# A change to a kernel

A Trainium2 kernel in Tile for eight cores. Each change is traced through the code before it is run; then its result is given, and at the end why.

## The inputs

From the reference program:

~~~python
D_MODEL = 1024
BATCH = 1
SEQ = 1024
DEPTH = 2
CHUNK = 64
HEAD_DIM = 64
A_Q_HEADS = 8
A_KV_HEADS = 2
A_WINDOW = 128
A_WINDOW_CHUNKS = A_WINDOW // CHUNK
B_HEADS = 8
SB_BLOCK = 128
C_HEADS = 16
C_LEFT_CHUNKS = 8
C_REL_CLIP = 256
C_REL_SIZE = (CHUNK - 1) + C_REL_CLIP + 1
T5_BUCKETS = 32
T5_MAX_DIST = 128
N_GROUPS = 4
EXPERTS_PER_GROUP = 8
N_EXPERTS = N_GROUPS * EXPERTS_PER_GROUP
D_EXPERT = 512
MOE_TOP_K = 2
MOE_BLOCK = 128
DEEPNORM_ALPHA = (2 * DEPTH) ** 0.25
DEEPNORM_BETA = (8 * DEPTH) ** -0.25
LN_EPS = 1e-5
NEG_INF = -1e30
N_EVEN = (DEPTH + 1) // 2
N_ODD = DEPTH // 2
A_Q_W = A_Q_HEADS * HEAD_DIM
A_KV_W = A_KV_HEADS * HEAD_DIM
B_W = B_HEADS * HEAD_DIM
AB_SPLIT_SIZES = (A_Q_W, A_KV_W, A_KV_W, B_W, B_W, B_W)
AB_IN = sum(AB_SPLIT_SIZES)
AB_OUT = A_Q_W + B_W
C_W = C_HEADS * HEAD_DIM
kernel_name = "hybrid_swa_stickbreak_chunkattn_hmoe"
_drawn_inputs = setup_float32
def setup_float32(seed: int = 0) -> dict:
    key = jax.random.key(0)
    ks = jax.random.split(key, 18)
    f32 = jnp.float32
    nrm = lambda k, shape, sc: jax.random.normal(k, shape, f32) * sc
    return {
        "x": nrm(ks[0], (BATCH, SEQ, D_MODEL), 1.0),
        "ab_w_in": nrm(ks[1], (N_EVEN, D_MODEL, AB_IN), D_MODEL ** -0.5),
        "ab_w_out": nrm(ks[2], (N_EVEN, AB_OUT, D_MODEL), AB_OUT ** -0.5 * DEEPNORM_BETA),
        "ab_sinks": nrm(ks[3], (N_EVEN, A_Q_HEADS), 0.5),
        "t5_bias": nrm(ks[4], (T5_BUCKETS, A_Q_HEADS), 0.5),
        "c_w_in": nrm(ks[5], (N_ODD, D_MODEL, 3 * C_W), D_MODEL ** -0.5),
        "c_w_out": nrm(ks[6], (N_ODD, C_W, D_MODEL), C_W ** -0.5 * DEEPNORM_BETA),
        "c_rel_bias": nrm(ks[7], (N_ODD, C_HEADS, C_REL_SIZE), 0.5),
        "ln_gain": 1.0 + nrm(ks[8], (DEPTH, 2, D_MODEL), 0.02),
        "ln_bias": nrm(ks[9], (DEPTH, 2, D_MODEL), 0.02),
        "moe_w_group": nrm(ks[10], (DEPTH, D_MODEL, N_GROUPS), D_MODEL ** -0.5),
        "moe_b_group": nrm(ks[11], (DEPTH, N_GROUPS), 0.01),
        "moe_w_router": nrm(ks[12], (DEPTH, N_GROUPS, D_MODEL, EXPERTS_PER_GROUP), D_MODEL ** -0.5),
        "moe_b_router": nrm(ks[13], (DEPTH, N_GROUPS, EXPERTS_PER_GROUP), 0.01),
        "moe_w_gate": nrm(ks[14], (DEPTH, N_EXPERTS, D_MODEL, D_EXPERT), D_MODEL ** -0.5),
        "moe_w_up": nrm(ks[15], (DEPTH, N_EXPERTS, D_MODEL, D_EXPERT), D_MODEL ** -0.5),
        "moe_w_down": nrm(ks[16], (DEPTH, N_EXPERTS, D_EXPERT, D_MODEL), D_EXPERT ** -0.5 * DEEPNORM_BETA),
    }
def setup_float32(seed=0):
    import zlib
    import numpy as np
    out = dict(_drawn_inputs(seed))
    spreads = {}
    factors = {'ab_sinks': 25.416,
     'c_rel_bias': 2.957,
     'moe_b_group': 17.033,
     'moe_b_router': 7.258,
     't5_bias': 2.956}
    for name, (base, spread) in spreads.items():
        noise = np.random.default_rng([zlib.crc32(name.encode()), seed]).standard_normal(out[name].shape)
        drawn = base * np.exp(spread * noise) if base else spread * noise
        out[name] = jnp.asarray(drawn.astype(out[name].dtype))
    for name, factor in factors.items():
        out[name] = (out[name] * factor).astype(out[name].dtype)
    return out
def setup_inputs():
    return {k: jnp.asarray(v).astype(jnp.bfloat16) for k, v in setup_float32(0).items()}
~~~

## The kernel

This version passes the check below. Parts that the changes do not touch are left out, as marked.

~~~python
import numpy as np
import ml_dtypes
import concourse.bass as bass
import concourse.tile as tile
from concourse import mybir
from concourse.libnrt import (
    TRN2_NUM_CORES_PER_NODE as NODE,
    PhysicalAddress,
    get_dma_mask_from_physical,
    logical_to_physical_core_id,
)
from concourse.kernels.custom_comms.mesh import (
    tile_mesh_alltoall_device,
    tile_mesh_einops_device,
)
ACT = mybir.ActivationFunctionType
ALU = mybir.AluOpType
AX = mybir.AxisListType
BF = mybir.dt.bfloat16
F32 = mybir.dt.float32
F16 = mybir.dt.float16
U32 = mybir.dt.uint32
RG = [list(range(8))]
NEG = -1e30
ALPHA = float((2 * 2) ** 0.25)
EPS = 1e-5
IA = 1.0 / ALPHA
C = 24
NE = 4
M = NE * C
def input_shard_spec():
    return {}
def _t5_bucket(rel):
    nb, max_exact = 16, 8
    ret = np.where(rel > 0, nb, 0)
    n = np.abs(rel)
    nf = np.maximum(n, 1).astype(np.float32)
    large = max_exact + (
        np.log(nf / np.float32(max_exact)) / np.float32(np.log(128 / max_exact)) * np.float32(nb - max_exact)
    ).astype(np.int32)
    large = np.minimum(large, nb - 1)
    return ret + np.where(n < max_exact, n, large)
def _constants():
    p = np.arange(128)
    ident = np.eye(128)
    tri = -(p[:, None] >= p[None, :]).astype(np.float32)
    nones = -np.ones((128, 128))
    upper = (p[:, None] < p[None, :]).astype(np.float32)
    anti = (p[:, None] + p[None, :] == 127).astype(np.float32)
    onehot = np.zeros((128, 384))
    r = np.arange(383)
    onehot[_t5_bucket(r - 255), r] = 1.0
    return np.concatenate([ident, tri, nones, upper, anti, onehot], axis=1).astype(ml_dtypes.bfloat16)
def kernel(tc, ins, outs):
    nc = tc.nc
# ... lines 56 to 58 left out
    def enter(guard):
        obj = guard.__enter__()
        ctx.append(guard)
        return obj
    const = enter(tc.sbuf_pool(name="const", bufs=1))
    wpool = enter(tc.sbuf_pool(name="wpool", bufs=2))
    pools = [wpool, wpool]
    keep = enter(tc.sbuf_pool(name="keep", bufs=1))
    psum1 = enter(tc.psum_pool(name="psum1", bufs=2))
    wide = [None]
    def open_wide(name):
        wide[0] = tc.psum_pool(name=name, bufs=1)
        return wide[0].__enter__()
    def close_wide():
        wide[0].__exit__(None, None, None)
    psum = [open_wide("wide0")]
    def pbank(shape, dtype=F32, name="pbank"):
        return psum1.tile(shape, dtype, name=name, tag="b1", bufs=2)
    def pbig(shape, dtype=F32, name="pbig"):
        return psum[0].tile(shape, dtype, name=name, tag="big", bufs=3)
    def after(inst, *others):
        for o in others:
            tc.add_manual_dep(
                inst.ins,
                o.ins.name,
                mybir.DependencyInfo(mybir.DependencyClass.Sync, mybir.DependencyReason.DATA),
                reason="bulk loads behind the small ones",
            )
    def act_set(name, pin=True):
        ins_ = nc.scalar.preload_act_table_set(name)
        if pin:
            tc.keep_in_program_order(ins_)
        return ins_
    def warm(n, scratch=None):
        if scratch is None:
            scratch = pbank([128, 512], name="warm")[:]
        for _ in range(n):
            nc.tensor.matmul(scratch, lhsT=zero[:, 0:128], rhs=zero[:], start=True, stop=True, skip_group_check=True)
    zero = const.tile([128, 512], BF, name="zero")
# ... lines 98 to 100 left out
    fence = []
    def evac(dst, src, scale=None):
        flip[0] ^= 1
        if flip[0]:
            if scale is None:
                nc.vector.tensor_copy(dst, src)
            else:
                nc.vector.tensor_scalar_mul(dst, src, scale)
        elif scale is None:
            nc.scalar.copy(dst, src)
        else:
            nc.scalar.mul(dst, src, scale)
    cst = const.tile([128, 1024], BF, name="cst")
    table = nc.inline_tensor(_constants(), name="cst_table")
    def load_constants(lo, hi):
        nc.sync.dma_start(out=cst[:, lo:hi], in_=table[:, lo:hi])
    load_constants(0, 128)
    ident, tri, nones, upper, anti = (cst[:, i * 128 : (i + 1) * 128] for i in range(5))
    oh5 = cst[0:32, 640 : 640 + 383]
    dram = enter(tc.tile_pool(name="dram", bufs=1, space=bass.MemoryType.DRAM))
    ph0 = tc.sbuf_pool(name="ph0", bufs=1)
    p0 = ph0.__enter__()
    wo = p0.tile([128, 8, 1024], BF, name="wo")
    qkA = p0.tile([64, 8, 2, 128], BF, name="qkA")
    qkB = p0.tile([128, 8, 2, 128], BF, name="qkB")
    v = p0.tile([128, 8, 128], BF, name="v")
    yT = p0.tile([128, 1024], BF, name="yT")
    outer0 = p0
    ph0a = tc.sbuf_pool(name="ph0a", bufs=1)
    p0 = ph0a.__enter__()
    xT = p0.tile([128, 8, 128], BF, name="xT")
    sendA = p0.tile([64, 8, 2, 128], BF, name="sendA")
    sendB = p0.tile([128, 8, 2, 128], BF, name="sendB")
    sendV = p0.tile([128, 8, 128], BF, name="sendV")
    w_ab = ins["ab_w_in"][0].rearrange("(t p) n -> p t n", p=128)
    t5c = const.tile([32, 1], BF, name="t5c")
    nc.scalar.dma_start(out=t5c[:], in_=ins["t5_bias"][:, bass.ds(pid, 1)])
    sink = const.tile([128, 1], BF, name="sink")
    nc.scalar.dma_start(out=sink[:], in_=ins["ab_sinks"][0:1, bass.ds(pid, 1)].partition_broadcast(128))
    xown = const.tile([128, 1024], BF, name="xown")
    nc.sync.dma_start(out=xown[:], in_=x_in[0, bass.ds(pid * 128, 128), :])
    def load_wab(name, lo, n):
        t = p0.tile([128, 8, n], BF, name=name)
        nc.sync.dma_start(out=t[:], in_=w_ab[:, :, lo : lo + n])
        return t
# ... lines 146 to 150 left out
    w_qa = p0.tile([128, 8, 512], BF, name="w_qa")
    rel = const.tile([128, 2, 3], BF, name="rel")
    nc.vector.memset(rel[64:128, :, 2], 0.0)
    for h in range(2):
        for kt in range(3):
            n = 128 if kt < 2 else 64
            nc.gpsimd.dma_start(
                out=rel[0:n, h, kt : kt + 1],
                in_=ins["c_rel_bias"][0, bass.ds(pid * 2 + h, 1), kt * 128 : kt * 128 + n].rearrange("o n -> n o"),
            )
    def before(block):
        nc.gpsimd.affine_select(
            out=block, in_=block, pattern=[[1, 128]], compare_op=ALU.is_gt, fill=0.0, base=0, channel_multiplier=-1
        )
    t5b = const.tile([32, 128], BF, name="t5b")
    nc.gpsimd.tensor_copy(t5b[:], t5c[:].to_broadcast([32, 128]))
    sinkf = const.tile([128, 1], F32, name="sinkf")
    nc.gpsimd.tensor_copy(sinkf[:], sink[:])
    wr = const.tile([128, 2, 8, 40], BF, name="wr")
    rb = const.tile([1, 2, 40], BF, name="rb")
    ones1 = const.tile([1, 128], BF, name="ones1")
# ... lines 172 to 190 left out
    nhalf = const.tile([128, 1], F32, name="nhalf")
    nc.vector.memset(nhalf[:], -0.5)
    iota = const.tile([128, 8 * M], F16, name="iota")
# ... lines 194 to 196 left out
    def load_ln(l, *behind, names=("ln_gain", "ln_bias")):
        for nm in names:
            lnt[nm] = keep.tile([128, 2, 1024], BF, name=nm)
            dma = nc.sync.dma_start(
                out=lnt[nm][:].rearrange("p k n -> p (k n)"),
                in_=ins[nm][l : l + 1].rearrange("o k n -> o (k n)").partition_broadcast(128),
            )
            after(dma, *behind)
    last_load = []
    def expert_weights(nm, l, e):
        return ins[nm][l, bass.ds(e, 1)].rearrange("o (t p) f -> p (o t) f", p=128)
    def load_weights(l, experts, *behind, parts=3):
        tiles = []
        last_load.clear()
        for e in experts:
            g = pools[e // 2].tile([128, 8, 512], BF, name="wg", tag="wg")
            u = pools[e // 2].tile([128, 8, 512], BF, name="wu", tag="wu")
            d = pools[e // 2].tile([128, 4, 1024], BF, name="wd", tag="wd")
            tiles.append((g, u, d))
            load_parts(l, e, tiles[-1], (0, 1, 2)[:parts], *behind)
        return tiles
    def load_parts(l, e, tiles, which, *behind):
        for k in which:
            nm = ("moe_w_gate", "moe_w_up", "moe_w_down")[k]
            dma = nc.sync.dma_start(out=tiles[k][:], in_=expert_weights(nm, l, e * 8 + pid))
            after(dma, *behind)
            last_load.append(dma)
    def load_wc(j, *behind):
        tag = ("wg", "wu", "wd")[j % 3]
        t = wpool.tile([128, 4, 1024] if tag == "wd" else [128, 8, 512], BF, name=tag, tag=tag)
        view = t[:].rearrange("p a b -> p (a b)").rearrange("p (t n) -> p t n", n=512)
        col = (1024, 1536, 0, 512, 2048, 2560)[j]
        dma = nc.sync.dma_start(out=view, in_=w_c[:, :, col : col + 512])
        after(dma, *behind)
        last_load.append(dma)
        wc1.append(view)
    def toeplitz(name, vec, width, n):
        buf = dram.tile([128, width], BF, name=name + "_d")
        nc.sync.dma_start(out=buf[:], in_=vec)
        res = const.tile([128, n], BF, name=name)
        b = buf[:]
        src = bass.AP(b.tensor, b.offset + 127, [[width - 1, 128], [1, n]])
        fence.append(nc.sync.dma_start(out=res[:], in_=src))
        return res
    qdone = [None]
    def transposed_heads(w, cols, dst, which, scale=None, ps=None):
        if ps is None:
            ps = pbank([128, 4, 128], name="heads")
        for j in range(cols // 128):
            for d in range(8):
                nc.tensor.matmul(
                    ps[:, j, :], lhsT=w[:, d, j * 128 : (j + 1) * 128], rhs=xT[:, d, :], start=d == 0, stop=d == 7
                )
        out_ = dst.rearrange("p (j o) k t -> p o j k t", o=2)
        done = []
        for o in range(2):
            a, b = out_[:, o, :, which], ps[64 * o : 64 * o + 64]
            if o == 0:
                if scale is None:
                    done.append(nc.scalar.copy(a, b))
                else:
                    done.append(nc.scalar.mul(a, b, scale))
            elif scale is None:
                done.append(nc.vector.tensor_copy(a, b))
            else:
                done.append(nc.vector.tensor_scalar_mul(a, b, scale))
        return done
    def project_kva():
        psk, psv = (pbig([128, 1024], name=n)[:, 0:128] for n in ("ka", "va"))
        for d in range(8):
            nc.tensor.matmul(psk, lhsT=w_kva[:, d, 0:128], rhs=xT[:, d, :], start=d == 0, stop=d == 7)
        for d in range(8):
            nc.tensor.matmul(psv, lhsT=xT[:, d, :], rhs=w_kva[:, d, 128:256], start=d == 0, stop=d == 7)
        for h in range(2):
# ... lines 271 to 273 left out
            )
            nc.scalar.copy(
                sendV[:, four, 0:64], psv[:, 64 * h : 64 * h + 64].unsqueeze(1).to_broadcast([128, 4, 64])
            )
    def project_vb():
        ps = pbank([128, 8, 64], name="vb")
        for d in range(8):
            nc.tensor.matmul(
                ps[:].rearrange("p s n -> p (s n)"), lhsT=xT[:, d, :], rhs=w_vb[:, d, :], start=d == 0, stop=d == 7
            )
        nc.vector.tensor_copy(sendV[:, :, 64:128], ps[:])
    def bias_a():
        pv = pbig([128, 1024], name="pv")[:, 0:383]
        nc.tensor.matmul(pv, lhsT=t5b[:], rhs=oh5, start=True, stop=True)
        vec5 = p0.tile([128, 383], BF, name="vec5")
        nc.vector.tensor_copy(vec5[:], pv)
        biasA = toeplitz("biasA", vec5[:], 383, 256)
        return biasA
# ... lines 292 to 295 left out
    relb = keep.tile([128, 2, 3, 128], BF, name="relb")
    def bias_vectors():
        after(nc.gpsimd.tensor_copy(relb[:], rel[:].unsqueeze(3).to_broadcast([128, 2, 3, 128])), weighed[0])
    def bias_c():
        for h in range(2):
            vecc = keep.tile([128, 767], BF, name=f"vecc{h}")
            pv2 = pbank([128, 320])
            for kt in range(3):
                n = 128 if kt < 2 else 64
                r0 = 702 - 128 * kt - (n - 1) - 383
                nc.tensor.matmul(
# ... lines 307 to 312 left out
    with tc.manual_schedule(engines={mybir.EngineType.PE, mybir.EngineType.DVE, mybir.EngineType.Activation}):
        warm(7)
        pt = pbank([128, 8, 128], BF, name="pt")
        for d in range(8):
            nc.tensor.transpose(pt[:, d, :], xown[:, d * 128 : (d + 1) * 128], ident)
        nc.vector.tensor_copy(xT[:], pt[:])
        warm(8, pbig([128, 1024], name="warm")[:, 0:512])
        transposed_heads(w_kb, 512, sendB[64:128], 1)
        warm(6, pbig([128, 1024], name="warm")[:, 0:512])
        sent = transposed_heads(w_qb, 512, sendB[64:128], 0, 0.125)
        tile_mesh_alltoall_device(
# ... lines 324 to 329 left out
        after(nc.sync.dma_start(out=w_qa[:], in_=w_ab[:, :, 0:512]), *sent)
        project_kva()
        act_set("softplus", False)
        biasA = bias_a()
        warm(5, pbig([128, 1024], name="warm")[:, 0:512])
        project_vb()
        tile_mesh_alltoall_device(tc, v[:], sendV[:], replica_groups=RG, stream="v")
    weights = []
    def load_wo(k, *behind):
        dma = nc.sync.dma_start(
            out=wo[64 * k : 64 * k + 64, :, :],
            in_=ins["ab_w_out"][0, 512 * k : 512 * k + 512, :].rearrange("(r p) n -> p r n", p=64),
        )
        after(dma, *behind)
    def load_rest(*behind):
        load_wo(1, *behind)
        load_router(0, *behind)
        weights.extend(load_weights(0, (0,), *behind, parts=2))
    ph0b = tc.sbuf_pool(name="ph0b", bufs=1)
    p0 = ph0b.__enter__()
    zs = []
    def slot_of(kb):
        return 1 + (kb + 1) % 2 if weighing and kb > 2 else kb % 3
    weighing = []
    def scores_b(kb, between=()):
        W = 1024 - 128 * kb
        while len(zs) < 3:
            zs.append(pbig([128, 1024], name=f"z{len(zs)}"))
        z = zs[slot_of(kb)]
        pieces = [(a, min(512, W - a)) for a in range(0, W, 512)]
# ... lines 360 to 376 left out
    def b_softplus(kb, between=()):
        W = 1024 - 128 * kb
        scores_b(kb, between)
        z = zs[slot_of(kb)]
        s = p0.tile([128, W], BF, name=f"sp{kb}")
# ... lines 382 to 384 left out
        if kb < 7:
            tail = p0.tile([128, W - 128], BF, name=f"tail{kb}")
# ... lines 387 to 390 left out
    def b_weights(kb):
        W = 1024 - 128 * kb
# ... lines 393 to 411 left out
        w = p0.tile([128, W], BF, name=f"wB{kb}")
# ... lines 413 to 429 left out
    mx = p0.tile([128, 8], F32, name="mx")
    nmx = p0.tile([128, 8], F32, name="nmx")
    sums = p0.tile([128, 8], F32, name="sums")
    esk = p0.tile([128, 8], F32, name="esk")
    pA = p0.tile([128, 8, 256], BF, name="pA")
    def a_scores(ps, i, j):
        lo = 0 if i else 128
        nc.tensor.matmul(
            ps[:, j, lo:256],
            lhsT=qkA[:, i, 0, :],
            rhs=qkA[:, i - 1 + lo // 128 : i + 1, 1, :],
            start=j == 0,
            stop=j == 1,
            skip_group_check=True,
        )
    def a_bias(ps, i2):
        sA = p0.tile([128, 2, 256], F32, name="sA", tag="sA", bufs=3)
        s2 = slice(2 * i2, 2 * i2 + 2)
        for j in range(2):
            i = 2 * i2 + j
            lo = 0 if i else 128
            if i == 0:
                nc.gpsimd.memset(sA[:, 0, 0:128], NEG)
# ... lines 453 to 458 left out
    def a_exp(ps, i2):
# ... lines 460 to 466 left out
        nc.vector.tensor_add(sums[:, s2], sums[:, s2], esk[:, s2])
        nc.vector.reciprocal(sums[:, s2], sums[:, s2])
        for j in range(2):
            i = 2 * i2 + j
            nc.vector.tensor_scalar_mul(pA[:, i, :], pA[:, i, :], sums[:, i : i + 1])
    def a_transpose(i4):
        pt = pbank([128, 4, 2, 128], BF, name="ptA")
        for j in range(4):
            i = 4 * i4 + j
            for k in range(2):
                nc.tensor.transpose(pt[:, j, k, :], pA[:, i, k * 128 : (k + 1) * 128], ident)
        ptS = p0.tile([128, 4, 2, 128], BF, name="ptS", tag="ptS", bufs=2)
        nc.vector.tensor_copy(ptS[:], pt[:])
        return ptS
    def a_values(i4, ptS):
        po = pbank([128, 512], name="poA")
        for j in range(4):
            i = 4 * i4 + j
            dst = po[0:64, j * 128 : (j + 1) * 128]
            if i > 0:
                nc.tensor.matmul(dst, lhsT=v[:, i - 1, 0:64], rhs=ptS[:, j, 0, :], start=True, stop=False)
            nc.tensor.matmul(dst, lhsT=v[:, i, 0:64], rhs=ptS[:, j, 1, :], start=i == 0, stop=True)
        nc.vector.tensor_scalar_mul(yT[0:64, i4 * 512 : (i4 + 1) * 512], po[0:64, :], IA)
    def a_pair(i2):
        ps = pbank([128, 2, 256], name="psA")
        return ps, [lambda z, j=j: a_scores(ps, 2 * i2 + j, j) for j in range(2)]
    with tc.manual_schedule(engines={mybir.EngineType.PE, mybir.EngineType.Activation}):
        ps = pbank([128, 4, 128], name="heads")
        for kb in range(7, -1, -1):
            b_softplus(kb)
            if 2 <= kb <= 4:
                warm(1, ps[:].rearrange("p j t -> p (j t)"))
            if kb == 4:
                load_wo(0, *softplus0)
# ... lines 501 to 515 left out
        def a_begin(i2):
            ps, parts = a_pair(i2)
            for f in parts:
                f(None)
            if i2 == 0:
                for rows, cols in ((slice(0, 64), slice(0, 64)), (slice(0, 64), slice(192, 256)), (slice(64, 128), slice(0, 128))):
                    after(nc.vector.memset(biasA[rows, cols], NEG), *softplus0)
            sA.append(a_bias(ps, i2))
# ... lines 524 to 558 left out
    def a2a_and_project(y, wo_tile, resid):
        yR = keep.tile([128, 8, 128], BF, name="yR")
        tile_mesh_alltoall_device(
            tc, yR[:], y[:].rearrange("p (s f) -> p s f", s=8), replica_groups=RG
        )
        mix = []
        with tc.manual_schedule(engines={mybir.EngineType.PE}):
            scratch = pbig([128, 1024], name="warm")[:, 0:512]
            for _ in range(6):
                sending[0] = nc.tensor.matmul(
                    scratch, lhsT=zero[:, 0:128], rhs=y[:, 512:1024], start=True, stop=True, skip_group_check=True
                )
            if not biasC:
                bias_c()
            for h in range(2):
                m = pbank([128, 512], name="mix")
                cols = slice(h * 512, (h + 1) * 512)
                nc.tensor.matmul(m[:], lhsT=ident, rhs=resid[:, cols], start=True, stop=False)
                for r in range(8):
                    mm = nc.tensor.matmul(m[:], lhsT=yR[:, r, :], rhs=wo_tile[:, r, cols], start=False, stop=r == 7)
                    projected[0] = mm
                mix.append(m)
            warm(8, pbig([128, 1024], name="warm")[:, 0:512])
        return mix
    def layer_norm(mix, li):
        gain, shift = lnt["ln_gain"][:, li % 2, :], lnt["ln_bias"][:, li % 2, :]
        stats = keep.tile([128, 2, 6], F32, name="ln_st")
        for h in range(2):
            nc.vector.bn_stats(stats[:, h, :], mix[h][:])
        mv = keep.tile([128, 2], F32, name="ln_mv")
        nc.vector.bn_aggr(mv[:], stats[:])
        rstd = keep.tile([128, 1], F32, name="ln_rs")
        nc.vector.tensor_scalar_add(rstd[:], mv[:, 1:2], EPS / (ALPHA * ALPHA))
        nc.gpsimd.tensor_tensor(rstd[:], rstd[:], nhalf[:], op=ALU.pow)
        tmp = keep.tile([128, 1024], F32, name="ln_t")
        yb = keep.tile([128, 1024], BF, name="ln_b", bufs=2)
# ... lines 595 to 600 left out
    def transpose_tokens(pool, yb, name):
        yt = pool.tile([128, 8, 128], BF, name=name)
        for h in range(2):
            pt = pbank([128, 4, 128], BF, name="ptT")
            for d in range(4):
                o = (4 * h + d) * 128
                nc.tensor.transpose(pt[:, d, :], yb[:, o : o + 128], ident)
            if h == 0:
                nc.scalar.copy(yt[:, 0:4, :], pt[:])
            else:
                nc.vector.tensor_copy(yt[:, 4:8, :], pt[:])
        return yt
    slot0 = const.tile([128, 32], F32, name="slot0")
# ... lines 614 to 617 left out
    def overflow(pool, l, xb, xt, wt, idx, wts2, V2, cnt):
        I32 = mybir.dt.int32
        g, u, dn = wt
        cmax = pool.tile([1, 1], F32, name="cmax")
        nc.vector.reduce_max(out=cmax[:], in_=cnt[0:1].rearrange("p s e -> p (s e)"), axis=AX.X)
        cmi = pool.tile([1, 1], I32, name="cmi")
        nc.vector.tensor_copy(cmi[:], cmax[:])
        top = nc.values_load(cmi[0:1, 0:1], min_val=0, max_val=128, skip_runtime_bounds_check_because="a count of 128 tokens")
        with tc.If(top > C, preferred_fallthrough_block=False):
            over = pool.tile([128, 32], F32, name="over")
            nc.vector.tensor_sub(over[:], V2[:], slot0[:])
            nc.vector.tensor_scalar(over[:], over[:], float(C), None, op0=ALU.is_ge)
            wov = pool.tile([128, 34], F32, name="wov")
            junk2 = pool.tile([128, 32], F32, name="junk2")
# ... lines 632 to 640 left out
            extra = pool.tile([128, 1024], F32, name="extra")
            nc.vector.tensor_copy(extra[:], xb[:])
            hO = pool.tile([128, 4, 128], BF, name="hO")
            sgO = pool.tile([128, 128], BF, name="sgO")
            left = pool.tile([1, 34], I32, name="left")
            nc.vector.memset(left[:], 0)
            nc.vector.tensor_copy(left[0:1, 0:32].rearrange("p (e s) -> p s e", e=NE), cnt[0:1])
            with tc.For_i(0, 32, 1) as ex:
# ... lines 649 to 651 left out
                with tc.If(held > C, preferred_fallthrough_block=False):
                    for dst, nm in ((g, "moe_w_gate"), (u, "moe_w_up"), (dn, "moe_w_down")):
                        nc.sync.dma_start(out=dst[:], in_=expert_weights(nm, l, ex))
                    for m in range(4):
                        pgo = pbank([128, 2, 128], name="pgo")
                        for k, wk in enumerate((g, u)):
                            for d in range(8):
# ... lines 659 to 667 left out
                    for h in range(2):
                        c = slice(h * 512, (h + 1) * 512)
                        poo = pbank([128, 512], name="poo")
                        for m in range(4):
                            nc.tensor.matmul(poo[:], lhsT=hO[:, m, :], rhs=dn[:, m, c], start=m == 0, stop=m == 3)
# ... lines 673 to 675 left out
                wsh = pool.tile([128, 33], F32, name="wsh")
                nc.vector.tensor_copy(wsh[:], wov[:, 1:34])
                nc.vector.tensor_copy(wov[:, 0:33], wsh[:])
                lsh = pool.tile([1, 33], I32, name="lsh")
# ... lines 680 to 682 left out
    def moe(pool, l, xb, wts):
        half = 4 * M
        xs = [pool.tile([128, 8, half], BF, name=f"xs{k}") for k in range(2)]
        xr = [pool.tile([128, 8, half], BF, name=f"xr{k}") for k in range(2)]
        cnt = pool.tile([16, 8, NE], BF, name="cnt")
        cnr = pool.tile([16, 8, NE], BF, name="cnr")
        P = pool.tile([128, 8 * M], BF, name="P")
        P2 = pool.tile([128, 8 * M], BF, name="P2")
        Ps = pool.tile([128, 8 * M], BF, name="Ps")
        g8 = pool.tile([128, 8], F32, name="g8")
        pen = pool.tile([128, 4], F32, name="pen")
        em = pool.tile([128, 4, 8], F32, name="em")
        t8 = pool.tile([128, 8], F32, name="t8")
        ti = pool.tile([128, 8], U32, name="ti")
        E = pool.tile([128, 32], BF, name="E")
        idx = pool.tile([128, 2], F32, name="idx")
        V = pool.tile([128, 32], F32, name="V")
        V2 = pool.tile([128, 32], F32, name="V2")
        slot = pool.tile([128, 2], F32, name="slot")
        junk = pool.tile([128, 2, 32], F32, name="junk")
        ngm = pool.tile([128, 2], F32, name="ngm")
        gs = pool.tile([128, 1], F32, name="gs")
        ge = pool.tile([128, 4], F32, name="ge")
        e1 = pool.tile([128, 1], F32, name="e1")
        wts2 = pool.tile([128, 2], F32, name="wts2")
        den = pool.tile([128, 1], F32, name="den")
        V_ = nc.vector
        with tc.manual_schedule(
            engines={mybir.EngineType.PE, mybir.EngineType.DVE, mybir.EngineType.Activation}
        ):
            xt = transpose_tokens(pool, xb, "x1T")
            pl = pbank([128, 40])
            nc.tensor.matmul(pl[:], lhsT=ones1[:], rhs=rb[:, l, :], start=True, stop=False)
            for d in range(8):
                nc.tensor.matmul(pl[:], lhsT=xt[:, d, :], rhs=wr[:, l, d, :], start=False, stop=d == 7)
            scratch = pbig([128, 1024], name="warm")[:, 0:512]
            warm(3, scratch)
            V_.max(g8[:], pl[:, 0:8])
            V_.tensor_scalar(pen[:], pl[:, 0:4], g8[:, 0:1], NEG, op0=ALU.is_lt, op1=ALU.mult)
# ... lines 722 to 726 left out
            V_.tensor_scalar(E[:], emf, t8[:, 1:2], None, op0=ALU.is_ge)
            pp = pbank([128, 64])
            nc.tensor.matmul(pp[:, 0:32], lhsT=upper, rhs=E[:], start=True, stop=True, skip_group_check=True)
            nc.tensor.matmul(pp[:, 32:64], lhsT=nones, rhs=E[:], start=True, stop=True, skip_group_check=True)
            warm(8, scratch)
            V_.max_index(ti[:], t8[:], emf)
            V_.tensor_copy(idx[:], ti[:, 0:2])
# ... lines 734 to 751 left out
            for d in range(8):
                pg = pbig([128, 1024], name="pg")
                for a, n in ((0, 512), (512, 8 * M - 512)):
                    hot = (P, P2) if d == 0 else (Ps,)
                    for one in hot:
                        nc.tensor.matmul(
# ... lines 758 to 762 left out
                        )
                dst = xs[d // 4][:, :, d % 4 * M : (d % 4 + 1) * M]
                src = pg[:, 0 : 8 * M].rearrange("p (s m) -> p s m", s=8)
                if d == 7:
                    packed = nc.scalar.copy(dst[:, 0:5], src[:, 0:5])
                    V_.tensor_copy(dst[:, 5:8], src[:, 5:8])
                elif d % 2 == 0:
                    nc.scalar.copy(dst, src)
                else:
                    V_.tensor_copy(dst, src)
                if d % 4 == 3:
                    tile_mesh_alltoall_device(
# ... lines 775 to 783 left out
            V_.tensor_scalar(den[:], e1[:], 1.0, gs[:], op0=ALU.add, op1=ALU.mult)
            V_.reciprocal(den[:], den[:])
            V_.tensor_scalar_mul(wts2[:, 0:1], den[:], IA)
            V_.tensor_mul(wts2[:, 1:2], wts2[:, 0:1], e1[:])
# ... lines 788 to 790 left out
            Po = pool.tile([128, 8 * M], BF, name="Po")
# ... lines 792 to 797 left out
            most = pool.tile([1, NE], F32, name="most")
            nc.vector.reduce_max(out=most[:], in_=cnr[0:1].rearrange("p s e -> p e s"), axis=AX.X)
            rows_i = pool.tile([1, NE], mybir.dt.int32, name="rows_i")
            nc.vector.tensor_scalar(rows_i[:], most[:], float(C), 1.0, op0=ALU.min, op1=ALU.max)
            PT = pool.tile([128, 2, NE, 128], BF, name="PT")
            pt = pbank([128, 2, NE, 128], BF, name="ptP")
            for k, rows in ((0, 128), (1, 64)):
                for e in range(NE):
                    nc.tensor.transpose(pt[0:rows, k, e, :], parts[k][:, e * rows : (e + 1) * rows], ident)
            nc.scalar.copy(PT[:, 0], pt[:, 0])
            nc.scalar.copy(PT[0:64, 1], pt[0:64, 1])
        rec = [pool.tile([128, NE, 1024], BF, name="rec0"), pool.tile([64, NE, 1024], BF, name="rec1")]
        hTs = {}
        acc3 = []
        def gate_up(e, m2):
            g, u, dn = wts[e]
            if m2 == 0:
                hTs[e] = pool.tile([128, 4, 8 * C], BF, name="hT", tag="hT", bufs=2)
# ... lines 816 to 834 left out
            sg = pool.tile([128, 2, 8, C], BF, name="sg", tag="sg", bufs=2)
            nc.scalar.activation(sg[:], pgt, ACT.Silu)
            for lo, n in ((0, 16), (16, 8)):
                for mm in range(2):
                    nc.vector.tensor_mul(
                        hT[:, 2 * m2 + mm, 8 * lo : 8 * (lo + n)].rearrange("p (s k) -> p s k", s=8),
                        sg[:, mm, :, lo : lo + n],
                        put[:, mm, :, lo : lo + n],
                    )
        def send(e, k, ob):
            tile_mesh_einops_device(
                tc,
                rec[k][:, e, :],
                ob[:],
                rearrange="R (S k) d -> S (R k) d",
                sizes={"S": 8},
                replica_groups=RG,
                stream=f"back{e % 2}{k}",
            )
        def down(e):
            dn, hT = wts[e][2], hTs[e]
            po = acc3[2]
            for h in range(2):
                for m in range(4):
                    nc.tensor.matmul(
                        po[:, h * 512 : (h + 1) * 512],
                        lhsT=hT[:, m, 0:128],
                        rhs=dn[:, m, h * 512 : (h + 1) * 512],
                        start=m == 0,
                        stop=m == 3,
                    )
            ob = pool.tile([128, 1024], BF, name="ob", tag="ob", bufs=2)
            nc.vector.tensor_copy(ob[:, 0:512], po[:, 0:512])
            nc.scalar.copy(ob[:, 512:1024], po[:, 512:1024])
            send(e, 0, ob)
            po2 = pbank([128, 512], name="po2")
            for m in range(4):
                for h in range(2):
                    nc.tensor.matmul(
                        po2[64 * h : 64 * h + 64, :],
                        lhsT=hT[:, m, 128:192],
                        rhs=dn[:, m, h * 512 : (h + 1) * 512],
                        start=m == 0,
                        stop=m == 3,
                        skip_group_check=True,
                    )
            ob2 = pool.tile([64, 1024], BF, name="ob2", tag="ob2", bufs=2)
            nc.vector.tensor_copy(ob2[:, 0:512], po2[0:64, :])
            nc.scalar.copy(ob2[:, 512:1024], po2[64:128, :])
            send(e, 1, ob2)
        n_e = []
        for e in range(NE):
            n_e.append(
                nc.values_load(
                    rows_i[0:1, e : e + 1], engines=[mybir.EngineType.PE], min_val=1, max_val=C,
                    skip_runtime_bounds_check_because="clamped to 1..C just above",
                )
            )
        with tc.manual_schedule(engines={mybir.EngineType.PE}):
            for k in range(3):
                acc3.append(pbig([128, 1024], name=f"acc{k}"))
                for h in range(2):
                    nc.tensor.matmul(acc3[k][:, 512 * h : 512 * h + 512], lhsT=zero[:, 0:128], rhs=zero[:], start=True, stop=True)
            warm(5, acc3[2][:, 0:512])
            for e in range(NE):
                nc.tensor.move_shape(
                    [nc.tensor.shape_register(2 * e), nc.tensor.shape_register(2 * e + 1)],
                    [[(1, n_e[e]), (C, 8)], [(1, n_e[e]), (half, 8)]],
                )
            for e in range(NE):
                gate_up(e, 0)
                if e:
                    down(e - 1)
                gate_up(e, 1)
            mix = [acc3[0][:, 0:512], acc3[0][:, 512:1024]]
            halves = [slice(0, 512), slice(512, 1024)]
            def combine(e, h):
                for k, rows in ((0, 128), (1, 64)):
                    last = nc.tensor.matmul(
                        mix[h],
                        lhsT=PT[0:rows, k, e, :],
                        rhs=rec[k][:, e, halves[h]],
                        start=e == 0 and k == 0,
                        stop=False,
                        skip_group_check=True,
                    )
                return last
            for e in range(2):
                for h in range(2):
                    combine(e, h)
            down(NE - 1)
            for h in range(2):
                combined[0] = combine(2, h)
            warm(8, acc3[1][:, 0:512])
        overflow(pool, l, xb, xt, wts[3], idx, wts2, V2, cnt)
        with tc.manual_schedule(engines={mybir.EngineType.PE}):
            for h in range(2):
                nc.tensor.matmul(
                    mix[h], lhsT=ident, rhs=xb[:, halves[h]], start=False, stop=False, skip_group_check=True
                )
            for h in range(2):
                combine(3, h)
        return mix
    acc = a2a_and_project(yT, wo, xown)
    ph0b.__exit__(None, None, None)
    ph0a.__exit__(None, None, None)
    ph0.__exit__(None, None, None)
    pools[1] = enter(tc.sbuf_pool(name="wpool2", bufs=2))
    load_parts(0, 0, weights[0], (2,), sending[0])
    weights.extend(load_weights(0, (1,), sending[0]))
    weights.extend(load_weights(0, (2,), projected[0], parts=1))
    weights.extend(load_weights(0, (3,), parts=0))
    x1b = layer_norm(acc, 0)
    with tc.sbuf_pool(name="moe0", bufs=1) as mp:
        acc = moe(mp, 0, x1b, weights)
        pools[:] = [pools[1], wpool]
        for j in (4, 5):
            load_wc(j, combined[0])
    x2b = layer_norm(acc, 1)
    with tc.sbuf_pool(name="ph1", bufs=1) as p1:
        x2T = transpose_tokens(p1, x2b, "x2T")
        sends = [p1.tile([128, 8, 128], BF, name=n) for n in ("k_send", "q_send", "v_send")]
        tiles1 = [p1.tile([128, 8, 128], BF, name=n) for n in ("kT1", "qT1", "v1")]
        with tc.manual_schedule(
            engines={mybir.EngineType.PE, mybir.EngineType.DVE, mybir.EngineType.Activation}
        ):
            for i in range(3):
                for h in range(2):
                    if h == 0:
                        ps = pbig([128, 1024], name="qkv0")[:, 0:512].rearrange("p (s n) -> p s n", s=4)
                    else:
                        ps = pbank([128, 4, 128], name="qkv1")[:]
                    if i < 2:
                        for s in range(4):
                            for d in range(8):
                                nc.tensor.matmul(
                                    ps[:, s, :],
                                    lhsT=wc1[2 * i + h][:, d, s * 128 : (s + 1) * 128],
                                    rhs=x2T[:, d, :],
                                    start=d == 0,
                                    stop=d == 7,
                                )
                    else:
                        for d in range(8):
                            nc.tensor.matmul(
                                ps.rearrange("p s n -> p (s n)"),
                                lhsT=x2T[:, d, :],
                                rhs=wc1[4 + h][:, d, :],
                                start=d == 0,
                                stop=d == 7,
                            )
                    dst, src = sends[i][:, 4 * h : 4 * h + 4, :], ps
                    if i == 1:
                        qdone[0] = nc.scalar.mul(dst, src, 0.125)
                    elif h == 0:
                        nc.scalar.copy(dst, src)
                    else:
                        qdone[0] = nc.vector.tensor_copy(dst, src)
                tile_mesh_alltoall_device(tc, tiles1[i][:], sends[i][:], replica_groups=RG, stream=f"qkv{i}")
        kT, qT = (t[:].rearrange("p r n -> p (r n)") for t in tiles1[:2])
        v = tiles1[2]
        wo1 = p1.tile([128, 8, 1024], BF, name="wo1")
        dma = nc.sync.dma_start(out=wo1[:], in_=ins["c_w_out"][0].rearrange("(r p) n -> p r n", p=128))
        after(dma, qdone[0])
        load_ln(1, qdone[0])
        load_router(1, qdone[0])
        weights = load_weights(1, (0,), qdone[0]) + load_weights(1, (1,), qdone[0], parts=1)
        yT1 = p1.tile([128, 1024], BF, name="yT1")
        ytok = p1.tile([128, 8, 128], BF, name="ytok")
        scores, probs, sums1, banks = {}, {}, {}, {}
        def blocks_of(i):
            return min(i, 4) + 1
        def c_scores(i):
            nk = blocks_of(i)
            W, t0 = 128 * nk, i - nk + 1
            for h in range(2):
                scores[i, h] = pbig([128, 1024], name="psC")
            sums1[i] = p1.tile([128, 2], F32, name="sm", tag="sm", bufs=4)
            for a in range(0, W, 512):
                b = min(W, a + 512)
                for h in range(2):
                    hs = slice(64 * h, 64 * h + 64)
                    nc.tensor.matmul(
                        scores[i, h][:, a:b],
                        lhsT=qT[hs, i * 128 : (i + 1) * 128],
                        rhs=kT[hs, t0 * 128 + a : t0 * 128 + b],
                        start=True,
                        stop=True,
                        skip_group_check=True,
                    )
        def c_softmax(i, h):
            W = 128 * blocks_of(i)
            neg = p1.tile([128, 640], F32, name="neg", tag="neg", bufs=3)
            nm = p1.tile([128, 1], F32, name="nm", tag="nm", bufs=4)
            nc.vector.tensor_tensor_reduce(
                out=neg[:, 0:W], in0=scores[i, h][:, 0:W], in1=biasC[h][:, 640 - W : 640], scale=-1.0, scalar=-NEG,
                op0=ALU.add, op1=ALU.min, accum_out=nm[:],
            )
            pb = p1.tile([128, 640], BF, name="pb", tag="pb", bufs=6)
            nc.scalar.activation(
                pb[:, 0:W], neg[:, 0:W], ACT.Exp, bias=nm[:], scale=-1.0, accum_out=sums1[i][:, h : h + 1]
            )
            probs[i, h] = pb
        def c_transpose(i, h):
            nk = blocks_of(i)
            bank = pbank([128, 512], name="ptC")
            pt = bank[:, 0:320].bitcast(BF).rearrange("p (k q) -> p k q", k=5)
            for k in range(nk):
                nc.tensor.transpose(pt[:, k, :], probs[i, h][:, k * 128 : (k + 1) * 128], ident)
            pts = p1.tile([128, 5, 128], BF, name="pts", tag="pts", bufs=4)
            banks[i, h] = (bank, pts)
            return pts[:, 0:nk, :], pt[:, 0:nk, :]
        def c_values(i, h):
            nk = blocks_of(i)
            hs = slice(64 * h, 64 * h + 64)
            bank, pts = banks[i, h]
            po = bank[:, 320:384]
            for k in range(nk):
                nc.tensor.matmul(
                    po, lhsT=pts[:, k, :], rhs=v[:, i - nk + 1 + k, hs], start=k == 0, stop=k == nk - 1
                )
            nc.vector.tensor_scalar(ytok[:, i, hs], po, sums1[i][:, h : h + 1], IA, op0=ALU.mult, op1=ALU.mult)
        with tc.manual_schedule(
            engines={mybir.EngineType.PE, mybir.EngineType.DVE, mybir.EngineType.Activation}
        ):
            after(act_set("exp_and_others", False), qdone[0])
            warm(6, pbig([128, 1024], name="warm")[:, 0:512])
            for i in range(2):
                c_scores(i)
                for h in range(2):
                    c_softmax(i, h)
            for i in range(8):
                if i < 3:
                    warm(3, pbig([128, 1024], name="warm")[:, 0:512])
                dst0, src0 = c_transpose(i, 0)
                dst1, src1 = c_transpose(i, 1)
                nc.scalar.copy(dst1, src1)
                nc.vector.tensor_copy(dst0, src0)
                nc.vector.reciprocal(sums1[i][:], sums1[i][:])
                if i + 2 < 8:
                    c_scores(i + 2)
                    c_softmax(i + 2, 0)
                c_values(i, 0)
                if i + 2 < 8:
                    c_softmax(i + 2, 1)
                c_values(i, 1)
                if i % 4 == 3:
                    pt = pbank([128, 4, 128], BF, name="ptY")
                    for j in range(4):
                        nc.tensor.transpose(pt[:, j, :], ytok[:, i - 3 + j, :], ident)
                    dst, src = yT1[:, (i - 3) * 128 : (i + 1) * 128], pt[:].rearrange("p j t -> p (j t)")
                    if i == 3:
                        nc.vector.tensor_copy(dst, src)
                    else:
                        nc.scalar.copy(dst, src)
        acc = a2a_and_project(yT1, wo1, x2b)
        load_parts(1, 1, weights[1], (1, 2), sending[0])
        weights.extend(load_weights(1, (2,), sending[0], parts=2))
        weights.extend(load_weights(1, (3,), parts=0))
    x3b = layer_norm(acc, 2)
    with tc.sbuf_pool(name="moe1", bufs=1) as mp:
        acc = moe(mp, 1, x3b, weights)
    x4b = layer_norm(acc, 3)
    with tc.sbuf_pool(name="fin", bufs=1) as fp:
        fin = fp.tile([128, 8, 1024], BF, name="fin")
        rows = out[0].rearrange("(r p) n -> p r n", p=128)
        with tc.collective(replica_groups=RG, shared_outs=[fin[:]], sems=1) as cc:
            (recv,) = cc.sems
            for arm in tc.SwitchCoreId([mybir.EngineType.Pool], n=4 * NODE):
                rank = arm.logical % 8
                if rank:
                    first = logical_to_physical_core_id(arm.logical - rank, arm.node_id_4 & 1, trn_type="TRN2")
                    mask = get_dma_mask_from_physical(arm.pa.phys, first)
                    pa = PhysicalAddress.from_phys(first)
                    cc.remote_dma(
                        fin[:, rank, :], x4b[:], remote_sem=recv, pid=pa.pnc, routing_id=pa.rid, dma_engine_mask=mask
                    )
                else:
                    arrivals = sum(
                        get_dma_mask_from_physical(
                            logical_to_physical_core_id(arm.logical + r, arm.node_id_4 & 1, trn_type="TRN2"), arm.pa.phys
                        ).bit_count()
                        for r in range(1, 8)
                    )
                    cc.wait_entry_barrier(synchronizes=[fin[:]])
                    cc.wait_inc(recv, arrivals, acquire=[fin[:]])
        with tc.If(pid == 0):
            nc.sync.dma_start(out=rows[:, 0, :], in_=x4b[:])
            nc.sync.dma_start(out=rows[:, 1:8, :], in_=fin[:, 1:8, :])
    close_wide()
    for guard in reversed(ctx):
        guard.__exit__(None, None, None)
~~~

## The check

Each version is built for the chip and then run in the instruction-level simulator with its race detector on. The run must end, and the outputs must be finite and agree with the reference within bounds. A version can fail by a data race, a semaphore race, a deadlock, NaN or inf, wrong values, a read of memory that it has not written, or a refusal by the build. The simulator fills memory that was never written with NaN and refuses most reads of bytes that still belong to an earlier tile. Tile gives a tile its slot at its first write; tiles of one tag take their slots in the order in which the code first writes them, while other ready work may be reordered; a deadlock over slots is found when the kernel is built.

## Change 1, to the kernel above

~~~diff
--- before.py
+++ after.py
@@ -1002,13 +1002,15 @@
         yT1 = p1.tile([128, 1024], BF, name="yT1")
         ytok = p1.tile([128, 8, 128], BF, name="ytok")
         scores, probs, sums1, banks = {}, {}, {}, {}
+        close_wide()
+        psum[0] = open_wide("wide1")
         def blocks_of(i):
             return min(i, 4) + 1
         def c_scores(i):
             nk = blocks_of(i)
             W, t0 = 128 * nk, i - nk + 1
             for h in range(2):
-                scores[i, h] = pbig([128, 1024], name="psC")
+                scores[i, h] = psum[0].tile([128, 1024], F32, name="psC", tag="s", bufs=2)
             sums1[i] = p1.tile([128, 2], F32, name="sm", tag="sm", bufs=4)
             for a in range(0, W, 512):
                 b = min(W, a + 512)
@@ -1037,7 +1039,10 @@
             probs[i, h] = pb
         def c_transpose(i, h):
             nk = blocks_of(i)
-            bank = pbank([128, 512], name="ptC")
+            if i % 2:
+                bank = psum[0].tile([128, 512], F32, name="ptC", tag="t", bufs=2)
+            else:
+                bank = pbank([128, 512], name="ptC")
             pt = bank[:, 0:320].bitcast(BF).rearrange("p (k q) -> p k q", k=5)
             for k in range(nk):
                 nc.tensor.transpose(pt[:, k, :], probs[i, h][:, k * 128 : (k + 1) * 128], ident)
@@ -1058,35 +1063,35 @@
             engines={mybir.EngineType.PE, mybir.EngineType.DVE, mybir.EngineType.Activation}
         ):
             after(act_set("exp_and_others", False), qdone[0])
-            warm(6, pbig([128, 1024], name="warm")[:, 0:512])
             for i in range(2):
                 c_scores(i)
                 for h in range(2):
                     c_softmax(i, h)
-            for i in range(8):
-                if i < 3:
-                    warm(3, pbig([128, 1024], name="warm")[:, 0:512])
-                dst0, src0 = c_transpose(i, 0)
-                dst1, src1 = c_transpose(i, 1)
-                nc.scalar.copy(dst1, src1)
-                nc.vector.tensor_copy(dst0, src0)
-                nc.vector.reciprocal(sums1[i][:], sums1[i][:])
+            for i in range(9):
+                if i < 8:
+                    moves = [c_transpose(i, h) for h in range(2)]
+                    nc.scalar.copy(*moves[1])
+                    nc.vector.tensor_copy(*moves[0])
+                    nc.vector.reciprocal(sums1[i][:], sums1[i][:])
                 if i + 2 < 8:
                     c_scores(i + 2)
-                    c_softmax(i + 2, 0)
-                c_values(i, 0)
-                if i + 2 < 8:
-                    c_softmax(i + 2, 1)
-                c_values(i, 1)
-                if i % 4 == 3:
-                    pt = pbank([128, 4, 128], BF, name="ptY")
+                for h in range(2):
+                    if i + 2 < 8:
+                        c_softmax(i + 2, h)
+                    if i:
+                        c_values(i - 1, h)
+                if i in (4, 8):
+                    pt = psum[0].tile([128, 1024], F32, name="ptY", tag="s", bufs=2)[:, 0:256].bitcast(BF)
+                    pt = pt.rearrange("p (j t) -> p j t", j=4)
                     for j in range(4):
-                        nc.tensor.transpose(pt[:, j, :], ytok[:, i - 3 + j, :], ident)
-                    dst, src = yT1[:, (i - 3) * 128 : (i + 1) * 128], pt[:].rearrange("p j t -> p (j t)")
-                    if i == 3:
+                        nc.tensor.transpose(pt[:, j, :], ytok[:, i - 4 + j, :], ident)
+                    dst, src = yT1[:, (i - 4) * 128 : i * 128], pt.rearrange("p j t -> p (j t)")
+                    if i == 4:
                         nc.vector.tensor_copy(dst, src)
                     else:
                         nc.scalar.copy(dst, src)
+        close_wide()
+        psum[0] = open_wide("wide2")
         acc = a2a_and_project(yT1, wo1, x2b)
         load_parts(1, 1, weights[1], (1, 2), sending[0])
         weights.extend(load_weights(1, (2,), sending[0], parts=2))
~~~

### Trace

1. The diff, hunk by hunk.
 - Before `blocks_of`: `close_wide()` and `psum[0] = open_wide("wide1")`; the wide PSUM pool is swapped.
 - `c_scores`: score tiles move from tag "big" (3 slots) to tag "s" (2 slots of 4 KiB).
 - `c_transpose`: odd `i` uses tag "t" (2 slots of 2 KiB); even `i` stays on "b1".
 - Main loop: both `warm` calls go; nine trips; `c_values` lags one trip; `ptY` moves to tag "s" with `ytok`/`yT1` indices shifted by one.
 - After the loop: `close_wide()`, `open_wide("wide2")`.

2. PSUM space. A partition holds 8 banks of 2 KiB. `psum1` holds "b1", 2 × 2048 = 4096 bytes. In wide1, "s" is 2 × 4096 = 8192 and "t" is 2 × 2048 = 4096. The sum is 16384 bytes, exactly 8 banks. Does a `pbig` call land in wide1 and add a third tag? Between the two swaps the printed calls are `c_scores`, `c_softmax`, `c_transpose`, `c_values` and `ptY`; none calls `pbig`, and both `warm(..., pbig(...))` lines are removed. `load_router(1, ...)`, partly unseen, runs before the swap. In wide2 "big" takes 12288 bytes, again 16384 in total. It fits.

3. Can the pool be closed here, with `p1` open above it? wide0 was entered after `psum1`, so it is the top PSUM pool. The SBUF pool `p1` is younger, but the base already calls the final `close_wide()` while `dram` and `wpool2`, both entered after wide0, are still open; only the order within one space is therefore exercised, and it is kept. Final `close_wide()` then closes wide2, since `wide[0]` is overwritten at each open.

4. Is a wide0 tile used after its close? The late ones are `acc3[0]`, returned as `mix` and read by `layer_norm(acc, 1)` before `p1` opens, and `qkv0`, evacuated by the copies into `sends`. Both uses precede the close in the code, and the new first writes depend on those releases. For wide1, the last tile is the `ptY` of trip 8, whose `nc.scalar.copy(dst, src)` precedes the second close. `a2a_and_project` then takes `pbig` through `psum[0]`, now wide2; `biasC` was filled on its first call. No stale handle remains.

5. Tag "s", by hand. Prologue: scores[0,0], [0,1] take s0, s1; softmax(0,·) on DVE frees them; scores[1,·] take them; softmax(1,·) follows. Trip 0: `c_scores(2)` waits for softmax(1,·), already earlier in DVE's order. Trip 4: `c_scores(6)` takes both, softmax(6,0), values(3,0), softmax(6,1), values(3,1); then `ptY` takes the slot that softmax(6,0) frees. DVE copies it to `yT1` in trip 4. Trip 5: `c_scores(7)` needs softmax(6,1) and that copy. Does DVE need something from PE behind that wait? Before it in DVE order stand only the trip 4 copy and the trip 5 copy of `moves[0]`, whose transposes PE issues before `c_scores(7)`. No cycle. Trip 8: softmax(7,·) ran in trip 5, so `ptY` finds a slot.

6. Banks of `c_transpose`, which now live across a trip. Trip 0: banks of (0,0), (0,1) take both "b1" slots. Trip 1: (1,·) take both "t" slots, and `c_values(0, h)` writes `bank[:, 320:384]` of the trip 0 banks; DVE scales them out. Trip 2: (2,·) need "b1", freed by those scales at the end of trip 1. Trip 3: (3,·) need "t", freed by values(1,·) in trip 2. Trip 7 uses "t", and trip 8 drains it. Nothing else takes "b1" in between, since `ptY` left that tag. Each wait points to an earlier trip.

7. SBUF rings with the lag. "sm" has 4: trip i creates sums1[i+2] while i-1, i and i+1 are still needed. Is that four or five? sums1[i-2] had its last read in `c_values(i-2)`, trip i-1, so four are live: exactly enough. Its first write, the Exp `accum_out`, waits on a DVE read of the previous trip.
 "pts" has 4: at trip i, two of i-1 and two of i; those of i-2 were last read by PE in trip i-1. Again enough. "pb" has 6: after the transposes of trip i, probs of i+1 and i+2 are live, four. "neg" (3) and "nm" (4) are written by DVE and read by the Exp in the same order as before.

8. Cross-engine order in a middle trip, i = 3. PE: transposes(3), scores(5), values(2,0), values(2,1). DVE: copy(3,0), reciprocal, softmax(5,0), scale(2,0), softmax(5,1), scale(2,1). ACT: copy(3,1), exp(5,0), exp(5,1). transposes(3) need exp(3,·) of trip 1. values(2,h) need the pts copies of trip 2. softmax(5,·) needs scores(5), ahead of values on PE. Every edge points back or to an instruction already issued ahead. The reciprocal of sums1[3] runs once, in trip 3, before values(3) in trip 4. It reads both columns, which exp(3,0) and exp(3,1) wrote.

9. PE and reader in one bank. `po` shares its bank with `pt`. Can the `start=True` of `c_values` spoil unread transposes? The Trainium skill's PSUM page says such a matmul clears only the written bits over the bank, not data, and the matmul reads `pts`, which the copy out of that same bank produced; the copy is thus done. One 64-column group is open per bank, ended at k = nk-1 before the next. The collision rule (two engines on one bank and quadrant) is met by that same dependency, and values of the two heads are in separate banks.

10. `ptY` view. A slice of 256 fp32 columns becomes 512 bf16, rearranged to [128, 4, 128]; 1 KiB, inside one bank. The transposes take bf16 `ytok` into bf16, even runs at aligned words. `pt` is already an AP, so `pt.rearrange` works as the earlier `bank[...].bitcast(BF).rearrange` does.

11. Indices. `i == 4`: `ytok[:, 0..3]`, written by values(0..3), the last in trip 4 itself ahead of the transposes; `yT1[:, 0:512]`. `i == 8`: tokens 4..7, values(7) in trip 8; `yT1[:, 512:1024]`. Scores: 0, 1 in the prologue, 2..7 in trips 0..5. Transposes: 0..7. Values: `if i:` gives 0..7. `*moves[1]` unpacks (`pts`, `pt`) as destination and source. Each block is done once.

12. Removed `warm` calls: they wrote only scratch that nothing reads, and no printed dependency hangs on them. `act_set` keeps its `after`. Uninitialised columns: softmax reads 0:W, which the pieces 0:512 and 512:W cover, W at most 640.

13. Weighing. The riskiest accesses are the transpose banks and the "sm"/"pts" rings, whose lives grew by a trip; the odd/even choice in `c_transpose` and `c_values(i - 1, h)` close them with exactly enough slots. No fault was found, so the version is expected to pass.

Verdict before the run: it passes the check (chance of passing: 90 in 100).

### Result

The version passed the check.

## Why change 1 passed

A near version deadlocked:

~~~text
concourse.bass_interp.DeadlockException: Deadlock detected!
Tile warm_1951 (needed by I-1952, InstMatmult from kernel.py::96) is waiting for a slot of tag 'b1' of pool 'psum1' (bufs=2); all of that tag's slots are held by ptC_1927, ptC_1930.
If the tiles on a line above must be live at the same time, raise bufs= for their tag or give some of them another tag.
Core 0, ins I-1953, InstMatmult from kernel.py::96 deadlocked waiting for instruction I-1952, InstMatmult from kernel.py::96 to start in instruction I-1953
Core 0, ins I-1954, InstMatmult from kernel.py::96 deadlocked waiting for instruction I-1953, InstMatmult from kernel.py::96 to start in instruction I-1954
[cut]
~~~

From that version to this one:

~~~diff
--- before.py
+++ after.py
@@ -1069,6 +1069,4 @@
                     c_softmax(i, h)
             for i in range(9):
-                if i < 3:
-                    warm(3)
                 if i < 8:
                     moves = [c_transpose(i, h) for h in range(2)]
@@ -1084,8 +1082,9 @@
                         c_values(i - 1, h)
                 if i in (4, 8):
-                    pt = pbank([128, 4, 128], BF, name="ptY")
+                    pt = psum[0].tile([128, 1024], F32, name="ptY", tag="s", bufs=2)[:, 0:256].bitcast(BF)
+                    pt = pt.rearrange("p (j t) -> p j t", j=4)
                     for j in range(4):
                         nc.tensor.transpose(pt[:, j, :], ytok[:, i - 4 + j, :], ident)
-                    dst, src = yT1[:, (i - 4) * 128 : i * 128], pt[:].rearrange("p j t -> p (j t)")
+                    dst, src = yT1[:, (i - 4) * 128 : i * 128], pt.rearrange("p j t -> p (j t)")
                     if i == 4:
                         nc.vector.tensor_copy(dst, src)
~~~

The easiest place to break is tag "b1". `c_values(i - 1, h)` now runs one trip late, so the two banks that an even trip takes by `pbank([128, 512], name="ptC")` stay live through part of the next trip. In trip 1 both slots belong to trip 0's banks until its values, later in PE's fixed order, are scaled out. Any other "b1" tile first written ahead of that on PE waits for ever.

The near version's `warm(3)` is such a tile: `warm` without a scratch takes a `pbank`. The message says `warm_1951` waits for "b1", held by `ptC_1927` and `ptC_1930`; that is likely trip 1. Its `ptY` in `pbank` would meet the same hold in trip 4, where trip 4's banks wait for values in trip 5 (not run).

This version drops the `warm(3)` lines and takes `ptY` from tag "s", where `softmax(6, ·)` frees a slot. Odd trips use tag "t". The four banks plus two score tiles fill 4096 + 4096 + 8192 = 16384 bytes, all of PSUM. The rule that a tile waits for a free slot of its tag is in the message; that PE keeps this order comes from the code's `manual_schedule`. The build found the deadlock, so no chip program came of it.

The trace in hindsight. The forecast was right. Step 6 decided it: it followed the banks across trips and noted that "Nothing else takes "b1" in between", which is what the near version broke. Step 5 carried the other half, the "s" slot for `ptY`.

Step 5 has one false sentence: "stand only the trip 4 copy and the trip 5 copy of `moves[0]`". Ahead of `c_softmax(7, 0)` in trip 5 the DVE also has trip 4's scale that ends `c_values(3, 1)` and trip 5's `nc.vector.reciprocal(sums1[i][:], sums1[i][:])`; neither needs anything from PE behind the wait, so the conclusion stands.

Steps 2 and 3 left the unseen `load_router` and the closing of wide0 under the open `p1` partly to inference; the passing build settles both.

To carry over. When a change makes a PSUM tile live one loop trip longer, list every other tile of its tag first written before its release in the engine's fixed order, warm-up scratch included.
